# A change to a kernel

A Trainium2 kernel in raw Bass. Each change is traced through the code before it is run; then its result is given, and at the end why.

## The inputs

From the reference program:

~~~python
D_MODEL = 1024
BATCH = 1
SEQ = 256
DEPTH = 2
GRID_W = 64
CTX_LEN = 256
EPS = 1e-6
F32 = jnp.float32
MLA_HEADS = 4
MLA_Q_RANK = 256
MLA_KV_RANK = 128
MLA_NOPE = 64
MLA_ROPE = 32
MLA_V = 64
MLA_QK = MLA_NOPE + MLA_ROPE
Q_BLOCK = 128
ROPE_BASE = 10000.0
HG_HEADS = 4
HG_DK = 64
HG_DV = 64
ML_HEADS = 4
ML_DK = 64
ML_DV = 64
RT_HEADS = 4
RT_DK = 64
RT_DV = 64
CHUNK = 64
N_BRANCH = 4
BRANCH_W = 256
D_FF = 4 * D_MODEL
IN_SIZES = (
    MLA_Q_RANK, MLA_KV_RANK, MLA_ROPE,
    HG_HEADS * HG_DK, HG_HEADS * HG_DV, HG_HEADS * HG_DK, HG_HEADS * HG_DK, HG_HEADS * HG_DV,
    ML_HEADS * ML_DK, ML_HEADS * ML_DK, ML_HEADS * ML_DV, ML_HEADS * ML_DV, 4 * ML_HEADS,
    RT_HEADS * RT_DK, RT_HEADS * RT_DK, RT_HEADS * RT_DV, RT_HEADS * RT_DV,
    N_BRANCH * D_MODEL,
)
IN_WIDTH = sum(IN_SIZES)
kernel_name = 'hybrid_mla_hgrn2_mlstm_retention_dit'
~~~

The reference program's inputs, by name, type and shape:

~~~text
x: float32 [1, 256, 1024]
c: float32 [1, 1024]
ctx: float32 [1, 256, 1024]
c_ctx: float32 [1024]
w_mod: float32 [2, 1024, 6144]
b_mod: float32 [2, 6144]
norm1_g: float32 [2, 1024]
norm2_g: float32 [2, 1024]
w_in: float32 [2, 1024, 7856]
mla_qa_g: float32 [2, 256]
mla_kva_g: float32 [2, 128]
w_uq: float32 [2, 256, 384]
w_ukv: float32 [2, 128, 512]
mla_qn_g: float32 [2, 96]
mla_kn_g: float32 [2, 96]
hg_lb_raw: float32 [2, 256]
hg_norm_g: float32 [2, 64]
ml_gate_b: float32 [2, 16]
ml_norm_g: float32 [2, 64]
rt_decay_logit: float32 [2, 2, 4]
rt_norm_g: float32 [2, 64]
w_branch: float32 [2, 4, 256, 1024]
w_out: float32 [2, 1024, 1024]
w_ff1: float32 [2, 1024, 4096]
w_ff2: float32 [2, 4096, 1024]
~~~

## The kernel

This version passes the check below. Parts that the changes do not touch are left out, as marked.

~~~python
from contextlib import ExitStack
import concourse.bass as bass
from concourse import mybir
ALU = mybir.AluOpType
ACT = mybir.ActivationFunctionType
F32 = mybir.dt.float32
F32R = mybir.dt.float32r
BF16 = mybir.dt.bfloat16
U16 = mybir.dt.uint16
AX_X = mybir.AxisListType.X
P = 128
D = 1024
KD = D // P
LAT = 256
T = 512
DEPTH = 2
HEADS = 4
HD = 64
QK = 96
EPS = 1e-6
LEVELS = [1, 2, 4, 8, 16, 32, 64]
ROTATING = 6
CONSTS = 3
MERGES = [(l, n, m) for l in range(DEPTH) for n in (2 - 1, 2, 3, 0) for m in range(KD)]
SLOTS = 3
SLOT = KD * 256 + 2 * 256
IN_COLS = {
    "ql": (0, 256), "kv": (256, 416),
    "hq": (416, 672), "hv": (672, 928), "hff": (928, 1184), "hfb": (1184, 1440), "hg": (1440, 1696),
    "mq": (1696, 1952), "mk": (1952, 2208), "mv": (2208, 2464), "mo": (2464, 2720), "mg": (2720, 2736),
    "rq": (2736, 2992), "rk": (2992, 3248), "rv": (3248, 3504), "rg": (3504, 3760),
}
GATES0 = 3760
MLA, HG, ML, RT = range(4)
FILL = {
    0: [("hg", 0), ("hg", 1)],
    1: [("mq", 0)], 2: [("mq", 1)], 4: [("mk", 0)], 8: [("mk", 1)],
    16: [("mv", 0), ("mv", 1)], 32: [("mv", 2), ("mv", 3)], 64: [("mo", 0)],
    128: [("mo", 1)],
}
class Signal:
    def __init__(self, sem, reached):
        self.sem, self.reached, self.count, self.events = sem, reached, 0, {}
    def up(self, event):
        self.count += 1
        self.events[event] = self.count
        return self.sem, 1
    def at(self, event):
        if self.reached and event not in self.reached:
            raise KeyError(event)
        return self.sem, self.reached.get(event, 1)
def extra(l, stage, i):
# ... lines 53 to 72 stand in the diff
ML_FILL = (5, 6, 7)
def rt_fill(l, n):
    return (n,) if l == 0 else (2 * n, 2 * n + 1)
PARTED = [("in", n) for n in ("hff", "hfb", "hv", "hg", "mq", "mk", "mv", "mo", "rq", "rk", "rv", "rg")]
PARTED += [("gate", HG, j) for j in range(4)] + [("in", "kv"), ("in", "ql")]
PARTED += [("gate", n, j) for n in (ML, RT, MLA) for j in range(4)] + [("out", b) for b in range(4)]
VALUES = ("hv", "mv", "rv")
FF_STEPS = 4 * KD
def part_key(l, part):
    return (part[0], l) + part[1:]
def part_product(l, part):
    kind, j = part[0], part[-1]
    if kind == "in":
        return j, l, 3 if j in VALUES else 1
    return ("wo", l, 2 * j + 1) if kind == "out" else ("gt", l, part[1], 2 * j + 1)
def before_part(l, part):
    n = PARTED.index(part) - 2
    if n >= 0:
        return part_product(l, PARTED[n])
    return part_product(l - 1, PARTED[n]) if l else None
def next_part(part):
    return PARTED[PARTED.index(part) + 1]
def ff_block(l, f):
    half, i = divmod(f, 2 * KD)
    return ("ff1", l, KD * half + i) if i < KD else ("ff2", l, i - KD, half)
def ff_product(l, f, j=1):
    kind, _, b, *half = ff_block(l, f)
    return ("f1", l, 2 * b + j) if kind == "ff1" else ("f2", l, b, half[0])
def gate_blocks(l, n, js=range(4)):
    return [key for j in js for key in [("gate", l, n, j)] + extra(l, "gate", (n, j))]
def weight_plan():
    plan = []
    for l in range(DEPTH):
        for n in ("hff", "hfb", "hq", "hv", "hg", "mq", "mk", "mv", "mo", "rq", "rk", "rv", "rg"):
            plan += [("in", l, n)] + extra(l, "in", n)
        plan += gate_blocks(l, HG)
        plan += [("in", l, "kv"), ("in", l, "ql")] + gate_blocks(l, ML, [0]) + [("up", l)]
        plan += gate_blocks(l, ML, [1, 2, 3])
        for n in (RT, MLA):
            plan += gate_blocks(l, n)
        plan += [("out", l, b) for b in range(4)]
        plan += [ff_block(l, 0), ff_block(l, 1)]
        for f in range(FF_STEPS):
            plan += ([ff_block(l, f + 2)] if f + 2 < FF_STEPS else []) + extra(l, "ff", f)
    return plan
# ... lines 118 to 135 left out
def build(nc, io, reached):
    with ExitStack() as ctx:
# ... lines 138 to 273 left out
        s_row = signal("modulation_rows")
        s_mod = signal("modulation")
# ... lines 276 to 320 left out
        def sources(key):
            kind, l = key[0], key[1]
            if kind == "mod":
# ... lines 324 to 367 left out
        def _(pe):
# ... lines 369 to 449 left out
            def modulation(key):
                pack = pack_of(key)
                i = key[2] - pack[1]
                w = weights(pe, key)[:, 0:2048].rearrange("p (k c) -> p k c", k=KD)
                ps = bank(("mrow", pack), fixed=1) if i == 0 else PS[ROTATING + 1]
                modulate_rows(ps, w, i, i == 0, key == pack_end(pack)).then_inc(*product.up(key))
                new_last[key] = key
            def modulation_columns(pack):
                n = pack[2]
                pe.wait_ge(*s_row.at(("row", pack)))
                ps = bank(("mcol", pack))
                for j in range(2):
                    last = pe.matmul(ps[:, j * 2 * n:(j + 1) * 2 * n], mrow[:, j * P:(j + 1) * P], tab("sel")[:, 0:2 * n],
                                     start=True, stop=True)
                last.then_inc(*product.up(("mcol", pack)))
# ... lines 465 to 515 left out
            def merge(l, n, ms=range(KD)):
                nt = T if l == 0 else LAT
                last_round = 1 if l == 0 else 0
                for m in ms:
                    j, i = divmod(m, 2)
                    slot = weights(pe, ("gate", l, n, j))
                    wb = slot[:, 2048:2560].rearrange("p (k c) -> p k c", k=2)
                    parted(("gt", l, n, m), l, ("gate", n, j), i, M_HI, M_LO, nt)
                    if m == 0:
                        pe.wait_ge(*s_og.at(("og", n, l, last_round if n == ML else 1)))
                    dense(("br", l, n, m), wb, i * P, OUT[:, n % 2], 2, nt)
                    if i:
                        new_last[("gate", l, n, j)] = ("br", l, n, m)
                    else:
                        for key in extra(l, "gate", (n, j)):
                            modulation(key)
# ... lines 532 to 583 left out
            def hgrn_values(l):
# ... lines 585 to 588 left out
                for j in range(2):
                    ps = bank(("o", HG, l, j), fixed=j)
# ... lines 591 to 605 left out
                    last.then_inc(*product.up(("o", HG, l, j)))
# ... lines 607 to 646 left out
            def mlstm(l):
# ... lines 648 to 654 left out
                for h in range(HEADS):
# ... lines 656 to 663 left out
                    merge(l, HG, HG_FILL[h])
# ... lines 665 to 698 left out
            def retention_values(l, j):
                pe.wait_ge(*s_rv.at(("prob", l, 2 * j + 1, 2 if l == 0 else 1)))
                ps = bank(("o", RT, l, j), fixed=j)
# ... lines 702 to 710 left out
                last.then_inc(*product.up(("o", RT, l, j)))
# ... lines 712 to 792 left out
            def mla_output(l, j, g, n):
                pe.wait_ge(*s_aa.at(("pt", l, 2 * j + 1, g, 1)))
                ps = bank(("o", MLA, l, j), fixed=j) if g == 0 else PS[ROTATING + j]
# ... lines 796 to 818 left out
                w_hi, w_lo = [w.rearrange("p (k c) -> p k c", k=kt) for w in ff_parts(l, f)]
                x_hi, x_lo = (H_HI, H_LO) if kind == "ff1" else (HID_HI, HID_LO)
                for j in range(width // P):
                    key = ff_product(l, f, j)
                    ps = bank(key)
                    c = slice(j * P, (j + 1) * P)
                    for k in range(kt):
                        if j == 0 and k % (kt // 2) == 0:
                            pe.wait_ge(*s_wlo.at((l, f, k // (kt // 2))))
                        if f % (2 * KD) == KD:
                            pe.wait_ge(*s_f2.at(("hid", l, 16 * half[0] + k)))
                        pe.matmul(ps[:, 0:nt], w_hi[:, k, c], x_hi[:, k, 0:nt], start=(k == 0), stop=False)
                        pe.matmul(ps[:, 0:nt], w_hi[:, k, c], x_lo[:, k, 0:nt], start=False, stop=False)
                        last = pe.matmul(ps[:, 0:nt], w_lo[:, k, c], x_hi[:, k, 0:nt], start=False, stop=(k == kt - 1))
                    last.then_inc(*product.up(key))
            def ff_first(l):
                nt = T if l == 0 else LAT
                tiles = [(f, j, bank(ff_product(l, f, j))) for f in range(2) for j in range(2)]
                for k in range(KD):
                    pe.wait_ge(*s_h.at(("h", l, 1, k)))
                    for f, j, ps in tiles:
                        w_hi, w_lo = [w.rearrange("p (k c) -> p k c", k=KD)[:, k, j * P:(j + 1) * P] for w in ff_parts(l, f)]
                        if j == 0 and k % 4 == 0:
                            pe.wait_ge(*s_wlo.at((l, f, k // 4)))
                        pe.matmul(ps[:, 0:nt], w_hi, H_HI[:, k, 0:nt], start=(k == 0), stop=False)
                        pe.matmul(ps[:, 0:nt], w_lo, H_HI[:, k, 0:nt], start=False, stop=False)
                    pe.wait_ge(*s_hl.at(("hl", l, k)))
                    for f, j, ps in tiles:
                        w_hi = ff_parts(l, f)[0].rearrange("p (k c) -> p k c", k=KD)[:, k, j * P:(j + 1) * P]
                        last = pe.matmul(ps[:, 0:nt], w_hi, H_LO[:, k, 0:nt], start=False, stop=(k == KD - 1))
                        if k == KD - 1:
                            last.then_inc(*product.up(ff_product(l, f, j)))
            pe.wait_ge(s_const.sem, 16 * CONSTS)
            for l in range(DEPTH):
                nt = T if l == 0 else LAT
                rounds = range(2 if l == 0 else 1)
                if l == 0:
                    first_rows(0)
                norm_sum(l, 0)
                first_products(l)
                def fill(tiles):
                    for name, j in tiles:
                        proj(l, name, j)
                        if j == (1 if name in VALUES else 0):
                            for key in extra(l, "in", name):
# ... lines 864 to 870 stand in the diff
                for L in LEVELS:
                    hgrn_level(l, L)
                    fill(FILL[L])
                hgrn_cross(l)
                fill(FILL[128])
                gate_products(l)
                fill([("rq", 0), ("rq", 1)])
                gate_columns(l)
                fill([("rk", 0), ("rk", 1)])
                mlstm_rows(l)
                hgrn_values(l)
                if l == 0:
                    modulation_columns(PACKS[0])
                mlstm_turn(l)
                for j in range(2):
                    proj(l, "rg", j)
                    if j == 0:
                        for i in range(2):
                            branch_sum(HG, l, i)
                merge(l, HG, [0, 1])
                mlstm(l)
                for j in range(2):
                    proj(l, "kv", j)
                for j in range(2):
                    proj(l, "ql", j)
                for g in rounds:
# ... lines 897 to 910 stand in the diff
                    mla_values(l, h, g, n)
                    merge(l, RT, rt_fill(l, n))
                    if n + 1 == len(work):
                        mla_spread(l)
                    if h % 2:
                        mla_output(l, h // 2, g, n)
                merge(l, MLA)
                for b in range(4):
                    for j in range(2):
                        parted(("wo", l, 2 * b + j), l, ("out", b), j, A_HI, A_LO, nt,
                               "a" if b + j == 0 else None)
                        if l == 0 and b + j == 0:
                            modulation_columns(PACKS[2])
                    new_last[("out", l, b)] = ("wo", l, 2 * b + 1)
                norm_sum(l, 1)
                ff_first(l)
                for f in range(1, FF_STEPS):
                    if f > 1:
                        ff_multiply(l, f)
                    if f - 1 in FF_PACKS and l == 0:
                        modulation_columns(FF_PACKS[f - 1])
                    for key in extra(l, "ff", f - 1) if f else []:
                        modulation(key)
        @block.sync
        def _(sp):
            def load(n):
                key = plan[n]
                if n >= SLOTS and blocks_last:
                    last = blocks_last[plan[n - SLOTS]]
                    before = plan[n - SLOTS]
                    user = s_wlo if before[0] in ("ff1", "ff2") and last[0] in range(DEPTH) else product
                    sp.wait_ge(*user.at(last))
                base = (n % SLOTS) * SLOT
                for a, b, src in sources(key):
                    sp.dma_start(ring[:, base + a:base + b], src).then_inc(loaded[n % SLOTS].sem, 16)
            sp.dma_start(csv, io["c"]).then_inc(s_const.sem, 16)
            sp.dma_start(par[:, :], io["params"]).then_inc(s_const.sem, 16)
            sp.dma_start(tf[:, :], io["tables"]).then_inc(s_const.sem, 16)
            for i in range(2):
                sp.dma_start(X[:, 4 * i:4 * i + 4], io["x"][:, 4 * i:4 * i + 4]).then_inc(s_input[i].sem, 16)
            def load_first(i):
                for x in range(2):
                    a = (i + FIRST * x) * 2048
                    sp.dma_start(unit(4 * (2 * i + x), 4), io["w_mod"][0, :, a:a + 2048]).then_inc(s_first[2 * i + x].sem, 16)
# ... lines 955 to 962 left out
            for n in range(3, len(plan)):
                load(n)
                if plan[n][0] == "gate" and plan[n][2:] == (HG, 1):
                    l = plan[n][1]
                    sp.wait_ge(*product.at(("o", HG, l, 1)))
# ... lines 968 to 973 left out
                if plan[n][0] == "gate" and plan[n][2:] == (RT, 2):
                    l = plan[n][1]
                    sp.wait_ge(*s_og.at(("og", RT, l, 1)))
# ... lines 977 to 980 left out
                if plan[n][0] == "up":
                    sp.wait_ge(*s_og.at(("og", HG, plan[n][1], 1)))
# ... lines 983 to 987 left out
        def _(act):
# ... lines 989 to 1028 left out
            def first_rows(i):
                ps = read(act, ("mrow", i))
                freed(("mrow", i), "modulation_rows", ("row", i))
# ... lines 1032 to 1035 left out
            def modulation_rows(pack):
                act.wait_ge(*product.at(pack_end(pack)))
                if PACKS.index(pack):
                    act.wait_ge(*product.at(("mcol", PACKS[PACKS.index(pack) - 1])))
                freed(("mrow", pack), "modulation_rows", ("row", pack))
                act.activation(mrow, PS[ROTATING + 1][:, 0:256], ACT.Copy).then_inc(*s_row.up(("row", pack)))
# ... lines 1042 to 1077 left out
            def merged_high(l, ks):
                nt = T if l == 0 else LAT
                for k in ks:
                    act.wait_ge(*s_ma.at(("acc", l, MLA, k)))
# ... lines 1082 to 1145 left out
            def branch_features(n, l):
# ... lines 1147 to 1151 left out
                if n == HG:
                    part_high(l, ("gate", HG, 0))
# ... lines 1154 to 1172 left out
            def merge(l, n, ms=range(KD)):
                nt = T if l == 0 else LAT
                for m in ms:
                    if m % 2 == 0:
                        part_high(l, next_part(("gate", n, m // 2)))
                    ps = read(act, ("gt", l, n, m))
                    freed(("gt", l, n, m), "merge_gate", ("sg", l, n, m))
                    i = MERGES.index((l, n, m))
                    if i >= 3:
                        before = MERGES[i - 3]
                        act.wait_ge(*(s_mv.at(("mp", *before)) if before[1] == HG else s_ma.at(("acc", *before))))
                    act.activation(SG[:, i % 3, 0:nt], ps[:, 0:nt], ACT.Sigmoid).then_inc(*s_sg.up(("sg", l, n, m)))
                    if n == MLA and m >= 2:
                        merged_high(l, [m - 2])
# ... lines 1187 to 1200 left out
            def mlstm(l):
# ... lines 1202 to 1207 left out
                for h in range(HEADS):
# ... lines 1209 to 1212 left out
                    merge(l, HG, HG_FILL[h])
# ... lines 1214 to 1226 left out
            def mla_latents(l):
                nt = T if l == 0 else LAT
                last_round = 1 if l == 0 else 0
                act.wait_ge(*s_og.at(("og", HG, l, 1)))
# ... lines 1231 to 1273 left out
                    for h in range(HEADS):
                        ps = read(act, ("ahs", l, x, h))
                        if x == 0:
                            act.wait_ge(*product.at(("ahs", l, 1, h)))
                        else:
                            act.wait_ge(*s_av.at(("hn", l, 0, h)))
                        freed(("ahs", l, x, h), "mla_scalar", ("hln", l, x, h))
                        act.activation(AP_[h][0:QK, 0:n], ps[0:QK, 0:n], ACT.Ln, bias=tab("eps", QK))\
                            .then_inc(*s_aa.up(("hln", l, x, h)))
                    for h in range(HEADS):
                        r = AP_[h][0:QK, 0:n]
                        act.wait_ge(*s_aa.at(("hln", l, x, h)))
                        act.activation(r, r, ACT.Exp, scale=-0.5).then_inc(*s_aa.up(("hrt", l, x, h)))
                merge(l, ML, [4])
            def mla_exp(l, h, g, n):
                w = T if g == 0 else LAT
                for i in range(2):
                    act.wait_ge(*s_av.at(("nmax", l, h, g, i)))
                    ps = bank_of(("as", l, h, g, i))
                    freed(("as", l, h, g, i), "mla_scalar", ("exp", l, h, g, i))
                    if n >= 2:
                        act.wait_ge(*product.at(("at", l, *work_of(l)[n - 2], i)))
                    c = 2 * (n % 2) + i
                    act.activation(AP_[c][:, 0:w], ps[:, 0:w], ACT.Exp, bias=sm[:, 52 + c:53 + c], scale=QK ** -0.5,
                                   accum_out=asum[:, g, 4 * i + h:4 * i + h + 1]).then_inc(*s_aa.up(("exp", l, h, g, i)))
            def mla_turned(l, h, g, n):
                s0 = 0 if g == 0 else 2
                for i in range(2):
                    ps = read(act, ("at", l, h, g, i))
                    freed(("at", l, h, g, i), "mla_scalar", ("pt", l, h, g, i))
                    if n >= 4:
                        hb, gb = work_of(l)[n - 4]
                        act.wait_ge(*product.at(("ao", l, hb // 2, gb)))
                    act.activation(APT[n % 4][:, s0:4, i * P:(i + 1) * P],
                                   ps[:, :].rearrange("p (s t) -> p s t", s=4)[:, s0:4, :], ACT.Copy)\
                        .then_inc(*s_aa.up(("pt", l, h, g, i)))
            act.wait_ge(s_const.sem, 16 * CONSTS)
            act.wait_ge(*s_mod.at("zero"))
            act.activation(wide[:, :, 14:16], csv, ACT.Silu).then_inc(*s_sil.up("wide"))
            act.wait_ge(*s_mod.at("lbdiff"))
            act.activation(lbt[:, 4:8], lbt[:, 0:4], ACT.Sigmoid).then_inc(*s_sil.up("lb"))
            retention_decays()
            for l in range(DEPTH):
                nt = T if l == 0 else LAT
                norm(l, 0)
# ... lines 1319 to 1325 stand in the diff
                part_high(l, ("in", "hg"))
                mask_zeros(l, 1)
                mask(l, 1)
                mask_zeros(l, 2)
                part_high(l, ("in", "mq"))
                for name, j in FILL[0]:
                    evac(l, name, j)
                for L in LEVELS[1:]:
                    mask(l, L)
                    if L < 64:
                        mask_zeros(l, 2 * L)
                    for name in {2: ("mk",), 4: ("mv",), 16: ("mo",)}.get(L, ()):
                        part_high(l, ("in", name))
                gate_high(l)
                part_high(l, ("in", "rq"))
                for name, j in FILL[64]:
                    evac(l, name, j)
                hgrn_cross(l)
                for name, j in FILL[128]:
                    evac(l, name, j)
                part_high(l, ("in", "rk"))
                gate_rows(l)
                mlstm_gates(l)
                part_high(l, ("in", "rv"))
                if l == 0:
                    modulation_rows(PACKS[0])
                part_high(l, ("in", "rg"))
                branch_features(HG, l)
                for j in range(2):
# ... lines 1355 to 1369 stand in the diff
                for n, (h, g) in enumerate(work):
                    if n + 1 < len(work):
                        mla_exp(l, *work[n + 1], n + 1)
                    mla_turned(l, h, g, n)
                    merge(l, RT, rt_fill(l, n))
                for j in range(2):
                    ps = read(act, ("rb", l, j))
                    freed(("rb", l, j), "branch_raw", ("rb", l, j))
                    act.activation(RS[:, j, 0:nt], ps[:, 0:nt], ACT.Copy).then_inc(*s_oa.up(("rb", l, j)))
                merge(l, MLA)
                if l == 0:
                    modulation_rows(PACKS[2])
                merged_high(l, [KD - 2, KD - 1])
                norm(l, 1)
                split_high(l, 2)
                for f in range(FF_STEPS):
                    first = ff_block(l, f)[0] == "ff1"
                    if first:
                        hidden(l, 2 * ff_block(l, f)[2])
                    m = f - 3 * KD
                    if m > 0 and l + 1 < DEPTH:
                        square(l + 1, 0, m - 1)
                    if 0 < f and f + 2 < FF_STEPS:
                        split_high(l, f + 2)
                    if first:
                        hidden(l, 2 * ff_block(l, f)[2] + 1)
                    if f in FF_PACKS and l == 0:
                        modulation_rows(FF_PACKS[f])
        @block.vector
        def _(dve):
            def norm(l, w):
                n = T if (w == 0 or l == 0) else LAT
                for k in [KD - 1] if l or w else range(1, KD):
                    sum_square(l, w, k)
                if l == 0 and w == 0:
                    for i in range(2):
                        dve.wait_ge(s_input[i].sem, 16)
                    first_modulation(0)
                dve.wait_ge(*s_sq.at(("rt", l, w)))
                raw = NR if w else ACC
                for k in range(KD):
                    if l == 0 and w == 0 and k and k % 2 == 0:
                        first_modulation(k // 2)
                    for s in range(n // LAT):
                        a = slice(s * LAT, (s + 1) * LAT)
# ... lines 1415 to 1478 left out
            def first_modulation(i):
                ps = read(dve, ("mcol", i))
                freed(("mcol", i), "modulation", ("first", i))
# ... lines 1482 to 1491 left out
            def modulation(pack):
                l, b, n = pack
                ps = read(dve, ("mcol", pack))
                freed(("mcol", pack), "modulation", pack)
                m = slice(2 * b, 2 * b + 2 * n)
                dve.tensor_tensor(modv[:, l, m, :].rearrange("p (x j) s -> p j x s", j=2),
                                  ps[:, 0:4 * n].rearrange("p (j x s) -> p j x s", j=2, x=n),
                                  prm(l, "bmod")[:, m].rearrange("p (x j) -> p j x", j=2).unsqueeze(3).broadcast_to([P, 2, n, 2]),
                                  ALU.add).then_inc(*s_mod.up(pack))
                for w, scale in ((0, 4), (1, 16)):
                    if (l or w) and b <= scale < b + n:
                        dve.wait_ge(*s_mod.at(pack))
                        if pack[1] + n < scale + 4:
                            continue
                        dve.scalar_tensor_tensor(out=coefv[:, l, w], in0=modv[:, l, 24 * w + 8:24 * w + 16, :], scalar=1.0,
                                                 in1=prm(l, ("g1", "g2")[w]).unsqueeze(2).broadcast_to([P, KD, 2]),
                                                 op0=ALU.add, op1=ALU.mult).then_inc(*s_mod.up(("coef", l, w)))
                        dve.wait_ge(*s_mod.at(("coef", l, w)))
# ... lines 1510 to 1601 left out
            def branch_features(n, l):
                nt = T if l == 0 else LAT
                gain = prm(l, {HG: "hgn", RT: "rtn"}[n])
                gate, name = {HG: (HGT, "hg"), RT: (RG, "rg")}[n]
# ... lines 1606 to 1611 left out
                if n == HG:
# ... lines 1613 to 1644 left out
            def merge(l, n, ms=range(KD)):
                nt = T if l == 0 else LAT
                for m in ms:
                    if m % 2 == 0:
                        part_low(l, next_part(("gate", n, m // 2)))
                    dve.wait_ge(*s_sg.at(("sg", l, n, m)))
                    ps = read(dve, ("br", l, n, m))
                    freed(("br", l, n, m), "merge_product", ("mp", l, n, m))
                    g = SG[:, MERGES.index((l, n, m)) % 3, 0:nt]
                    dve.tensor_tensor(ACC[:, m, 0:nt] if n == HG else g, ps[:, 0:nt], g, ALU.mult)\
                        .then_inc(*s_mv.up(("mp", l, n, m)))
                    if n == MLA and m >= 2:
                        merged_low(l, [m - 2])
# ... lines 1658 to 1687 left out
            def mlstm_rows(l):
                rows = slice(0, 64)
                dve.wait_ge(*s_ov.at(("on", HG, l, 1)))
# ... lines 1691 to 1707 left out
            def mlstm(l):
                nt = T if l == 0 else LAT
                nb = 6 if l == 0 else 4
                for h in range(HEADS):
# ... lines 1712 to 1731 left out
                    merge(l, HG, HG_FILL[h])
# ... lines 1733 to 1752 left out
                        if h >= 2:
                            dve.wait_ge(*s_lp.at(("add", l, h - 2)))
                        out = LTMP[:, h % 2, 0:n * HD].rearrange("p (s f) -> p s f", f=HD)
                    dve.tensor_tensor(out, o[:, :, 0:HD], t.unsqueeze(2).broadcast_to([P, n, HD]), ALU.mult)\
                        .then_inc(*s_lv.up(("out", l, h, d)))
            def retention_decays():
                for l in range(DEPTH):
                    dve.wait_ge(*s_la.at(("rln", l)))
                    dve.scalar_tensor_tensor(out=sm[:, 8 * l:8 * l + 8], in0=sm[:, 8 * l:8 * l + 8], scalar=0.0,
                                             in1=sm[:, 32 + 8 * l:40 + 8 * l], op0=ALU.min, op1=ALU.subtract)\
                        .then_inc(*s_rv.up(("lgam", l)))
            def retention_turn(l):
                for x, src in enumerate((RQ, RK)):
                    ps = read(dve, ("rr", l, x))
                    freed(("rr", l, x), "retention_vector", ("sin", l, x))
                    dve.wait_ge(s_rtab.sem, 16 * (l + 1))
                    tmp = unit(20).rearrange("p (j t) -> p j t", j=2)
                    v = src[:, :, 0:LAT]
                    dve.tensor_tensor(tmp, ps[:, :].rearrange("p (j t) -> p j t", j=2),
                                      RSIN.unsqueeze(1).broadcast_to([P, 2, LAT]), ALU.mult).then_inc(*s_rv.up(("sin", l, x)))
                    dve.tensor_tensor(v, v, RCOS.unsqueeze(1).broadcast_to([P, 2, LAT]), ALU.mult)\
                        .then_inc(*s_rv.up(("cos", l, x)))
                    dve.wait_ge(*s_rv.at(("cos", l, x)))
                    dve.tensor_tensor(v, v, tmp, ALU.add).then_inc(*s_rv.up(("rot", l, x)))
                    dve.wait_ge(*s_rv.at(("rot", l, x)))
            def retention_probs(l, j):
                for b in range(3 if l == 0 else 2):
                    for h in (2 * j, 2 * j + 1):
                        if b == 0:
                            dve.wait_ge(*s_rp.at(("d", l, h)))
                        ps = read(dve, ("rqk", l, h, b))
                        freed(("rqk", l, h, b), "retention_vector", ("prob", l, h, b))
                        dve.scalar_tensor_tensor(out=RPTS[h][b], in0=ps[:, :], scalar=HD ** -0.5,
                                                 in1=RD[h][:, 512 * (b % 2):512 * (b % 2) + 512],
                                                 op0=ALU.mult, op1=ALU.mult).then_inc(*s_rv.up(("prob", l, h, b)))
            def retention(l):
                merge(l, ML, [5])
                for j in range(2):
                    mla_turn(l, 0, j)
                retention_probs(l, 0)
                merge(l, ML, [6])
                for j in range(2):
                    mla_turn(l, 1, j)
                retention_probs(l, 1)
                merge(l, ML, [7])
# ... lines 1798 to 1803 stand in the diff
                merge(l, ML, [1])
                ps = read(dve, ("kvb", l))
                freed(("kvb", l), "mla_vector", ("kvn", l))
                dve.scalar_tensor_tensor(out=AKV, in0=AKV, scalar=prm(l, "kva"), in1=ps[:, :],
                                         op0=ALU.mult, op1=ALU.mult).then_inc(*s_av.up(("kvn", l)))
                ps = read(dve, ("qlb", l))
                freed(("qlb", l), "mla_vector", ("qln", l))
                for j in range(2):
                    last = dve.scalar_tensor_tensor(out=AQL[:, j, 0:nt], in0=AQL[:, j, 0:nt], scalar=prm(l, "qa")[:, j:j + 1],
                                                    in1=ps[:, 0:nt], op0=ALU.mult, op1=ALU.mult)
                last.then_inc(*s_av.up(("qln", l)))
                for h in range(HEADS):
                    ps = read(dve, ("aq", l, h))
                    freed(("aq", l, h), "mla_vector", ("aqc", l, h))
                    dve.tensor_copy(AQ[0:QK, h, 0:nt], ps[0:QK, 0:nt]).then_inc(*s_av.up(("aqc", l, h)))
                for h in range(HEADS):
                    ps = read(dve, ("ak", l, h))
                    freed(("ak", l, h), "mla_vector", ("akc", l, h))
                    dve.tensor_copy(AK[0:64, h, :], ps[0:64, :]).then_inc(*s_av.up(("akc", l, h)))
                for s in range(4):
                    ps = read(dve, ("av", l, s))
                    freed(("av", l, s), "mla_vector", ("avc", l, s))
                    dve.tensor_copy(AV[:, s, :], ps[:, 0:256]).then_inc(*s_av.up(("avc", l, s)))
            def mla_head_norms(l):
                nt = T if l == 0 else LAT
                merge(l, ML, [2, 3])
                for x in range(2):
                    src = (AQ, AK)[x]
                    n = nt if x == 0 else T
                    for h in range(HEADS):
                        dve.wait_ge(*s_aa.at(("hrt", l, x, h)))
                        dve.scalar_tensor_tensor(out=src[0:QK, h, 0:n], in0=src[0:QK, h, 0:n],
                                                 scalar=prm(l, ("qn", "kn")[x], QK), in1=AP_[h][0:QK, 0:n],
                                                 op0=ALU.mult, op1=ALU.mult).then_inc(*s_av.up(("hn", l, x, h)))
                merge(l, ML, [4])
            def mla_turn(l, x, j):
                src = (AQ, AK)[x]
                ps = read(dve, ("ar", l, x, j))
                freed(("ar", l, x, j), "mla_vector", ("sin", l, x, j))
                dve.wait_ge(s_atab.sem, 16 * (l + 1))
                v = src[0:QK, 2 * j:2 * j + 2, 0:LAT]
                tmp = unit(44)[0:QK].rearrange("p (j t) -> p j t", j=2)
                dve.tensor_tensor(tmp, ps[0:QK, :].rearrange("p (j t) -> p j t", j=2),
                                  ASIN.unsqueeze(1).broadcast_to([QK, 2, LAT]), ALU.mult)\
                    .then_inc(*s_av.up(("sin", l, x, j)))
# ... lines 1849 to 1851 left out
                dve.tensor_tensor(v, v, tmp, ALU.add).then_inc(*s_av.up(("rope", l, x, j)))
                dve.wait_ge(*s_av.at(("rope", l, x, j)))
            def mla_max(l, h, g, n):
                w = T if g == 0 else LAT
                for i in range(2):
                    c = 2 * (n % 2) + i
                    ps = read(dve, ("as", l, h, g, i))
                    dve.tensor_reduce(sm[:, 48 + c:49 + c], ps[:, 0:w], AX_X, ALU.max).then_inc(*s_av.up(("max", l, h, g, i)))
                    dve.wait_ge(*s_av.at(("max", l, h, g, i)))
                    dve.tensor_scalar(sm[:, 52 + c:53 + c], sm[:, 48 + c:49 + c], -(QK ** -0.5), None, ALU.mult)\
                        .then_inc(*s_av.up(("nmax", l, h, g, i)))
            def residual(l, product_key, event):
                nt = T if l == 0 else LAT
                _, _, w, m = event
                ps = read(dve, product_key)
                freed(product_key, "residual", event)
                x = X if w else XR
                for s in range(nt // LAT):
                    a = slice(s * LAT, (s + 1) * LAT)
                    last = dve.scalar_tensor_tensor(out=X[:, m, a], in0=ps[:, a],
                                                    scalar=modv[:, l, 16 + 24 * w + m, s:s + 1], in1=x[:, m, a],
                                                    op0=ALU.mult, op1=ALU.add)
                last.then_inc(*s_x.up(event))
            dve.memset(GP, 0.0)
            dve.memset(lbefore, 0.0)
            dve.memset(FP, 0.0)
            dve.memset(lbt[:, :], 0.0)
            dve.memset(wide, 0.0)
            dve.memset(zero4, 0.0).then_inc(*s_mod.up("zero"))
            dve.wait_ge(s_const.sem, 16 * CONSTS)
            dve.wait_ge(*s_mod.at("zero"))
            dve.tensor_tensor(lbt[:, 0:4], prm(1, "lb"), prm(0, "lb"), ALU.subtract).then_inc(*s_mod.up("lbdiff"))
            for l in range(DEPTH):
                dve.tensor_copy(sm[:, 8 * l:8 * l + 8], prm(l, "dec")).then_inc(*s_rv.up(("deccopy", l)))
            dve.wait_ge(*s_sil.at("lb"))
            dve.tensor_scalar(lbt[:, 8:12], zero4, -1.0, 1.0, ALU.mult, ALU.add)
            dve.tensor_scalar(lbt[:, 12:16], lbt[:, 4:8], -1.0, 1.0, ALU.mult, ALU.add).then_inc(*s_mod.up("oml"))
            dve.wait_ge(*s_mod.at("oml"))
            for l in range(DEPTH):
                nt = T if l == 0 else LAT
                norm(l, 0)
                if l == 0:
                    retention_decays()
                part_low(l, ("in", "hq"))
# ... lines 1896 to 1902 stand in the diff
                hgrn_place(l, 0)
                hgrn_decay0(l)
                part_low(l, ("in", "mq"))
                query_decay(l, 1)
                gate_product(l, 1)
                for L in LEVELS:
                    if L < 64:
                        query_decay(l, 2 * L)
                    key_decay(l, L)
                    if L < 64:
                        gate_product(l, 2 * L)
                    hgrn_place(l, L)
                    for name, j in FILL[L]:
                        evac(l, name, j)
                    for name in {1: ("mk",), 4: ("mv",), 16: ("mo",), 64: ("rq",)}.get(L, ()):
                        part_low(l, ("in", name))
                gate_low(l)
                query_decay(l, 128)
                key_decay(l, 128)
                part_low(l, ("in", "rk"))
                for name, j in (("rq", 0), ("rq", 1), ("mg", 0)):
                    evac(l, name, j)
                mlstm_gates(l)
                part_low(l, ("in", "rv"))
                for j in range(2):
                    evac(l, "rk", j)
                mlstm_columns(l)
                for j in range(4):
                    evac(l, "rv", j)
                part_low(l, ("in", "rg"))
                if l == 0:
                    modulation(PACKS[0])
                branch_features(HG, l)
                mlstm_rows(l)
                merge(l, HG, [0, 1])
                mlstm(l)
                part_low(l, ("in", "ql"))
                branch_tokens(l)
                retention_turn(l)
                mla_latents(l)
                mla_head_norms(l)
                retention(l)
# ... lines 1945 to 1952 stand in the diff
                    else:
                        dve.wait_ge(*s_aa.at(("exp", l, HEADS - 1, g, 1)))
                        dve.reciprocal(asum[:, 0:g + 1], asum[:, 0:g + 1]).then_inc(*s_av.up(("asum", l)))
                    merge(l, RT, rt_fill(l, n))
                for j in range(2):
                    dve.wait_ge(*product.at(("ao", l, j, nt // LAT - 1)))
                    dve.wait_ge(*s_oa.at(("rb", l, j)))
                    freed(("o", MLA, l, j), "branch_gated", ("og", MLA, l, j))
                    dve.tensor_tensor(OUT[:, MLA % 2, j, 0:nt], PS[ROTATING + j][:, 0:nt], RS[:, j, 0:nt], ALU.mult)\
                        .then_inc(*s_og.up(("og", MLA, l, j)))
                merge(l, MLA)
                merged_low(l, [KD - 2, KD - 1])
                for m in range(KD):
                    if m in (0, 2, 4):
                        part_low(l, ("out", 1 + m // 2))
                    if m == 0:
                        dve.wait_ge(s_xr.sem, 16 * (l + 1))
                    residual(l, ("wo", l, m), ("x", l, 0, m))
                    if m > 1:
                        sum_square(l, 1, m - 1)
                    if l == 0 and m == 0:
                        modulation(PACKS[2])
                    if m in (4, 6):
                        split_low(l, m // 2 - 2)
                norm(l, 1)
                split_low(l, 2)
                for f in range(FF_STEPS):
                    kind, _, b, *half = ff_block(l, f)
                    if kind == "ff1":
                        hidden(l, 2 * b)
                    if 0 < f and f + 2 < FF_STEPS:
                        split_low(l, f + 2)
                    if kind == "ff1":
                        hidden(l, 2 * b + 1)
                    else:
                        if f == FF_STEPS - 1 and l + 1 < DEPTH:
                            part_low(l + 1, ("in", "hff"))
                            part_low(l + 1, ("in", "hfb"))
                        if half[0]:
                            dve.wait_ge(*s_x.at(("half", l, 1, b)))
                        residual(l, ("f2", l, b, half[0]), (("half", "x")[half[0]], l, 1, b))
                        if half[0] and b > 1 and l + 1 < DEPTH:
                            sum_square(l + 1, 0, b - 1)
                    if f - 1 in FF_PACKS and l == 0:
                        modulation(FF_PACKS[f - 1])
        @block.gpsimd
        def _(pool):
            def merge(l, n, ms=range(KD)):
                nt = T if l == 0 else LAT
                for m in ms:
                    pool.wait_ge(*s_mv.at(("mp", l, n, m)))
                    before = MERGES[MERGES.index((l, n, m)) - KD]
                    if before[1] != HG:
                        pool.wait_ge(*s_ma.at(("acc", *before)))
                    pool.tensor_tensor(ACC[:, m, 0:nt], ACC[:, m, 0:nt], SG[:, MERGES.index((l, n, m)) % 3, 0:nt], ALU.add)\
                        .then_inc(*s_ma.up(("acc", l, n, m)))
# ... lines 2009 to 2042 left out
            for l in range(DEPTH):
# ... lines 2044 to 2051 left out
                merge(l, RT)
                merge(l, MLA)
# ... lines 2054 to 2180 left out
~~~

## The check

Each version is built for the chip and then run in the instruction-level simulator with its race detector on. The run must end, and the outputs must be finite and agree with the reference within bounds. A version can fail by a data race, a semaphore race, a deadlock, NaN or inf, wrong values, a read of memory that it has not written, or a refusal by the build. The simulator fills memory that was never written with NaN and refuses most reads of bytes that still belong to an earlier tile.

## Change 1, to the kernel above

~~~diff
--- before.py
+++ after.py
@@ -53,20 +53,21 @@
     if l:
         return []
     if stage == "ff":
-        return [("mod", 1, i - i // 4)] if i % 4 != 3 else []
+        j = i - 4 - (i - 4) // 7
+        return [("mod", 0, 20 + i)] if i < 4 else [("mod", 1, j)] if (i - 4) % 7 != 6 else []
     if stage == "in":
         return [("mod", 0, 8 + IN_EXTRA.index(i))] if i in IN_EXTRA else []
     n, j = i
-    return [("mod", 0, {HG: 12, ML: 16, MLA: 20}[n] + j)] if n != RT else []
+    return [("mod", 0, {HG: 12, MLA: 16}[n] + j)] if n in (HG, MLA) else []
 IN_EXTRA = ("hq", "hv", "rq", "rk")
-PACKS = [(0, 8, 4), (0, 12, 8), (0, 20, 4), (1, 0, 8), (1, 8, 8), (1, 16, 8)]
+PACKS = [(0, 8, 4), (0, 12, 4), (0, 16, 4), (0, 20, 4), (1, 0, 8), (1, 8, 8), (1, 16, 8)]
 def pack_of(key):
     _, l, b = key
     return next(p for p in PACKS if p[0] == l and p[1] <= b < p[1] + p[2])
 def pack_end(pack):
     l, b, n = pack
     return "mod", l, b + n - 1
-FF_PACKS = {10: PACKS[3], 21: PACKS[4]}
+FF_PACKS = {4: PACKS[3], 13: PACKS[4], 22: PACKS[5]}
 FIRST = 4
 FIRST_TILES = [(name, j) for name in ("hff", "hfb") for j in range(2)]
 HG_FILL = [(2, 3), (4, 5), (6,), (7,)]
@@ -864,7 +865,7 @@
                                 modulation(key)
                 fill([("hq", 0), ("hq", 1)])
                 if l:
-                    modulation_columns(PACKS[5])
+                    modulation_columns(PACKS[6])
                 fill([("hv", j) for j in range(4)])
                 hgrn_level(l, 0)
                 fill(FILL[0])
@@ -897,14 +898,14 @@
                     branch_turn(ML, l, g)
                 retention_turn(l)
                 merge(l, ML, [0])
+                if l == 0:
+                    modulation_columns(PACKS[1])
                 mla_heads(l)
                 retention(l)
                 work = work_of(l)
                 mla_scores(l, *work[0])
                 for j in range(2):
                     branch_sum(RT, l, j)
-                if l == 0:
-                    modulation_columns(PACKS[1])
                 for n, (h, g) in enumerate(work):
                     if n + 1 < len(work):
                         mla_scores(l, *work[n + 1])
@@ -1319,7 +1320,7 @@
                 part_high(l, ("in", "hq"))
                 part_high(l, ("in", "hv"))
                 if l:
-                    modulation_rows(PACKS[5])
+                    modulation_rows(PACKS[6])
                 for name in ("hff", "hfb", "hq"):
                     for j in range(2):
                         evac(l, name, j)
@@ -1355,15 +1356,14 @@
                     evac(l, "rg", j)
                 merge(l, HG, [0, 1])
                 mlstm(l)
+                if l == 0:
+                    modulation_rows(PACKS[1])
                 part_high(l, ("in", "ql"))
                 branch_tokens(l)
                 part_high(l, ("gate", ML, 0))
                 mla_latents(l)
                 mla_head_norms(l)
-                merge(l, ML, ML_FILL[:2])
-                if l == 0:
-                    modulation_rows(PACKS[1])
-                merge(l, ML, ML_FILL[2:])
+                merge(l, ML, ML_FILL)
                 branch_features(RT, l)
                 work = work_of(l)
                 mla_exp(l, *work[0], 0)
@@ -1798,6 +1798,8 @@
             def mla_latents(l):
                 nt = T if l == 0 else LAT
                 merge(l, ML, [0])
+                if l == 0:
+                    modulation(PACKS[1])
                 dve.wait_ge(*s_aa.at(("kvrt", l)))
                 dve.wait_ge(*s_aa.at(("qlrt", l)))
                 dve.reciprocal(aroot[:, 0:4 + nt // P], aroot[:, 0:4 + nt // P]).then_inc(*s_av.up(("rec", l)))
@@ -1896,7 +1898,7 @@
                 part_low(l, ("in", "hv"))
                 hgrn_gates(l)
                 if l:
-                    modulation(PACKS[5])
+                    modulation(PACKS[6])
                 part_low(l, ("in", "hg"))
                 for j in range(4):
                     evac(l, "hv", j)
@@ -1945,8 +1947,6 @@
                 work = work_of(l)
                 mla_max(l, *work[0], 0)
                 branch_features(RT, l)
-                if l == 0:
-                    modulation(PACKS[1])
                 for n, (h, g) in enumerate(work):
                     if n + 1 < len(work):
                         mla_max(l, *work[n + 1], n + 1)
~~~

### Trace

1. Hunks in order.
 - `extra`: new ff formula (`mod 0` blocks 20..23 at i<4, then `mod 1`); gate extras only for HG (12+j) and MLA (16+j).
 - `PACKS` grows to seven; `FF_PACKS` becomes {4: P3, 13: P4, 22: P5}.
 - PE, layer 1: columns of P6 instead of the old P5.
 - PE, layer 0: columns of P1 move from after `branch_sum(RT...)` to after `merge(l, ML, [0])`.
 - ACT: rows of P6 in layer 1; rows of P1 move to after `mlstm(l)`; `ML_FILL` is merged in one call.
 - DVE: `modulation(PACKS[1])` moves into `mla_latents`; layer 1 uses P6.
 - Touched: `mrow`, PS[7], one rotating bank per pack, `modv`, `coefv`, ring slots, `product`, `s_row`, `s_mod`.

2. Is every block produced once? For i=0..3, blocks are (0,20..23). With t=i-4, t=6,13,20,27 are skipped. t=0 gives 0, t=5 gives 5, t=7 gives 6, t=17 gives 15, t=26 gives 23. That is 24 blocks of layer 1. The last has i=30 and PE runs it at f=31. Gates give 12..15 and 16..19, the "in" blocks 8..11. Complete, and `weight_plan` calls the same function.

3. Do the FF packs close before they are read?
 - P3=(0,20,4): block 23 has i=3, PE f=4. ACT `modulation_rows` at f=4 waits `product.at(pack_end(pack))`. PE columns come at f=5, before block (1,0), which has i=4.
 - P4=(1,0,8): j=7 is t=8, i=12, PE f=13. ACT rows at f=13, columns at f=14, then i=13 starts P5.
 - P5: j=15 is i=21, PE f=22. ACT at f=22, columns at f=23, then i=22 starts P6.
 Each first block takes PS[7] through `bank(("mrow", pack), fixed=1)`, whose previous holder is released by `("row", pack)`. Rows precede that start each time, so no accumulation is cut.

4. Can the ring deadlock during FF? The longest run without a gap is i=0..9. Around f=4 the plan is ff4, mod i=2, ff5, mod i=3, ff6. ff6 waits for mod i=2, used at PE f=3. ACT splits ff6 at f=4, before the rows of P3. Mod i=4 waits for the split of ff5, done at f=3. At f=13, ff15 waits for mod i=11, used at PE f=12. Every wait points backwards.

5. Gate ring without ML extras: kv, ql, ML0, up, ML1, ML2, ML3, RT0, RT1, RT2.
 - up waits for kv, ML1 for ql, ML2 for ML0 (`("br", ML, 1)`), ML3 for up, RT0 for ML1 (`br` 3), RT1 for ML2 (`br` 5), RT2 for ML3 (`br` 7).
 - ACT and DVE ask for ML1 at m=0, ML2 at m=2, ML3 at m=4, RT0 at m=6, RT1 at RT m=0, RT2 at RT m=2. Each needed release comes from an earlier PE instruction; up belongs to `mla_heads`, whose results ACT uses before its m=4 merge.
 - The load of up now waits on kv rather than ql. The loads after it still wait on `("og", HG, l, 1)`; their targets are in left-out lines.
 No cycle is found.

6. Moved P1. Block 15 is issued in the HG merge at m=6, under head 2 of `mlstm`. ACT rows come after `mlstm`, wait for that product and for mcol P0, both earlier on PE. PE columns wait `s_row`. DVE reads the bank after `merge(l, ML, [0])`, as PE issued it: gt, br, mcol. The `mcol` read is before the `kvrt` waits on DVE, and PE reaches it before `mla_heads`. ACT does its rows before `mla_latents`, so it is not held by that. PS[7] is released by row P1 before `("o", RT, l, 1)` claims it. The row copy into `mrow` for P2 waits mcol P1.

7. Does `coefv[:, 0, 1]` still get built? P1: 12<=16<16 is false. P2=(0,16,4): 16<=16<20, and 16+4 is not below 20, so it is built at `wo` m=0, before `norm(l, 1)`. Shift columns 24..31 come from P1. Layer 1: P4 has 0<=4<8 with 8>=8; P6 has 16<=16<24. Whether `norm` names an event in left-out lines cannot be seen; `modulation` itself waits for the coef event.

8. Now the late one: `modv` rows 40..47 come from P3, written on DVE at f=5. First reader is `residual` at f=8, `modv[:, l, 16 + 24 * w + m, ...]` with m=0, and it has no `s_mod` wait. The Trainium skill's VectorE page warns that the DRAIN alone does not make a same-engine read after write safe. Is it ordered otherwise? Bank reuse: after mcol come f1 12, 13, 14, 15, f2 0, and only f2 1 returns to the mcol bank, so this chain misses block 0.

9. Another chain covers it. At f=8, `f % (2 * KD) == KD` holds and PE waits `s_f2.at(("hid", l, 16 * half[0] + k))` up to k=15. Hidden tiles 12..15 are produced at f=6 and f=7. DVE's `hidden(l, 2 * b + 1)` at f=7 follows the P3 add in its FIFO. Its body is not printed, but HID_LO parts handled there feed the matmuls of f=8. DVE then reads f2 0 after the product. The add at f=5 has finished by then, with many vector instructions between. Old P2 had no direct wait either, but this place stands on the chain just described.

10. Operands: P1 and P2 with n=4 give `sel` columns 0:8 and mcol width 16, the shape P0 uses. P4..P6 keep n=8. At f=14 DVE reads f2 then mcol, and at f=23 both hidden tiles then mcol; PE issues them in those orders. Layer 1 waits mcol P5 before overwriting `mrow`.

11. Forecast: block coverage, pack order, coefficients and ring releases all close. The riskiest new access is the f=8 `residual` reading `modv` written at f=5, closed by the `s_f2` wait to tile 15 before the f2 product. Remaining doubt sits in left-out loads and `norm` lines. A pass is expected.

Verdict before the run: it passes the check (chance of passing: 86 in 100).

### Result

The version passed the check.

## Why change 1 passed

A near version deadlocked:

~~~text
DeadlockException: Deadlock detected!
simulate(): machine quiescent with 5 timeline(s) still parked — deadlock:
  Core 0: PE waits for ACT, ACT waits for PE.
  Core 0: PE is stuck at I-3614 (EventSemaphore, just before kernel.py:463): modulation_rows (Sem118) is 7 and must be >= 8. ACT I-10952 (Activation, kernel.py:1042) would add 1, but comes 1 instruction after I-10951, where ACT is stuck; 3 more instructions would add to it.
[cut]
~~~

From that version to this one:

~~~diff
--- before.py
+++ after.py
@@ -68,5 +68,5 @@
     l, b, n = pack
     return "mod", l, b + n - 1
-FF_PACKS = {3: PACKS[3], 12: PACKS[4], 21: PACKS[5]}
+FF_PACKS = {4: PACKS[3], 13: PACKS[4], 22: PACKS[5]}
 FIRST = 4
 FIRST_TILES = [(name, j) for name in ("hff", "hfb") for j in range(2)]
~~~

The easiest place to break was the point in the FF loop where a pack's columns are formed. PE at step f runs `if f - 1 in FF_PACKS` with `modulation_columns` first, and only then the blocks of `extra(l, "ff", f - 1)`. So a pack's key must exceed the i of its last block.

`extra` puts block 23 at i=3, block (1, 7) at i=12 and block (1, 15) at i=21. The keys 4, 13 and 22 are each one later. PE issues block 23 at f=4 and forms its columns at f=5, before block (1, 0).

The near version had keys 3, 12 and 21. At f=4 PE would wait for `("row", pack)` before issuing block 23, while ACT `modulation_rows` waits for `product.at(pack_end(pack))`, which is block 23. The message fits: seven row increments had been made (four first rows, `PACKS[0]`, `PACKS[1]`, `PACKS[2]`), the eighth belongs to `PACKS[3]`, and three more would follow. It does not print what ACT waits for; likely it is that product.

The deciding rule comes from the code: on one in-order queue, the producing block must stand before the wait that depends on it. The chip is not run.

The trace in hindsight. The forecast was right. Step 3 decided it: block 23 is issued at f=4, "PE columns come at f=5", and the same spacing gives 13/14 and 22/23. A recount bears these out, and the near version's deadlock is exactly the lost spacing.



Step 9 leans on the unprinted body of `hidden` and on which instruction increments `s_f2`; step 7 leaves `norm` open, and step 5 leaves open the loads after "up". The pass shows that the simulator found no fault there, but does not name the chain that orders the `modv` read at f=8, and it settles nothing about the chip.

To carry over. When packs or their blocks move in a loop that forms columns before it issues that step's extra block, compute the last block's step for each pack and check that its column step comes later on PE and before the next pack's first block.
